# A change to a kernel

A Trainium2 kernel in Tile. Each change is traced through the code before it is run; then its result is given, and at the end why.

## The inputs

From the reference program:

~~~python
D_MODEL = 1024
BATCH = 1
SEQ = 1024
DEPTH = 1
NSA_HEADS = 8
NSA_KV_GROUPS = 2
NSA_GROUP = NSA_HEADS // NSA_KV_GROUPS
NSA_HEAD_DIM = 64
ROPE_DIM = NSA_HEAD_DIM // 4
ROPE_THETA = 500000.0
CMP_BLOCK = 32
CMP_STRIDE = 16
CMP_HIDDEN = 256
SLC_BLOCK = 64
SLC_TOPK = 16
WINDOW = 512
Q_BLOCK = 128
RET_HEADS = 4
RET_QK_DIM = 128
RET_V_DIM = 256
RET_CHUNK = 128
RET_ROPE_THETA = 10000.0
D_FF = 2816
CONV_WIDTH = 3
EPS = 1e-6
NEG = -1e30
NSA_Q_W = NSA_HEADS * NSA_HEAD_DIM
NSA_KV_W = NSA_KV_GROUPS * NSA_HEAD_DIM
RET_QK_W = RET_HEADS * RET_QK_DIM
RET_V_W = RET_HEADS * RET_V_DIM
IN_SPLITS = (NSA_Q_W, 6 * NSA_KV_W, 3 * NSA_HEADS, RET_QK_W, RET_QK_W, RET_V_W, RET_V_W, 2 * D_MODEL)
IN_PROJ_W = sum(IN_SPLITS)
kernel_name = 'hybrid_nsa_retention_convffn'
_drawn_inputs = setup_inputs
def setup_inputs(seed: int = 0) -> dict:
    key = jax.random.key(seed)
    ks = jax.random.split(key, 20)
    f32 = jnp.float32
    L = DEPTH
    def nrm(k, shape, fan_in):
        return jax.random.normal(k, shape, f32) * (fan_in ** -0.5)
    def gain(k, shape):
        return 1.0 + 0.02 * jax.random.normal(k, shape, f32)
    return {
        'x': jax.random.normal(ks[0], (BATCH, SEQ, D_MODEL), f32),
        'norm_mix_w': gain(ks[1], (L, D_MODEL)),
        'w_in': nrm(ks[2], (L, D_MODEL, IN_PROJ_W), D_MODEL),
        'cmp_pe_k': 0.02 * jax.random.normal(ks[3], (L, CMP_BLOCK, NSA_HEAD_DIM), f32),
        'cmp_w1_k': nrm(ks[4], (L, CMP_BLOCK * NSA_HEAD_DIM, CMP_HIDDEN), CMP_BLOCK * NSA_HEAD_DIM),
        'cmp_w2_k': nrm(ks[5], (L, CMP_HIDDEN, NSA_HEAD_DIM), CMP_HIDDEN),
        'cmp_pe_v': 0.02 * jax.random.normal(ks[6], (L, CMP_BLOCK, NSA_HEAD_DIM), f32),
        'cmp_w1_v': nrm(ks[7], (L, CMP_BLOCK * NSA_HEAD_DIM, CMP_HIDDEN), CMP_BLOCK * NSA_HEAD_DIM),
        'cmp_w2_v': nrm(ks[8], (L, CMP_HIDDEN, NSA_HEAD_DIM), CMP_HIDDEN),
        'w_nsa_branch': nrm(ks[9], (L, NSA_Q_W, D_MODEL), NSA_Q_W),
        'ret_gn_w': gain(ks[10], (L, RET_HEADS, RET_V_DIM)),
        'w_ret_branch': nrm(ks[11], (L, RET_V_W, D_MODEL), RET_V_W),
        'w_mix_out': nrm(ks[12], (L, D_MODEL, D_MODEL), D_MODEL),
        'norm_ffn_w': gain(ks[13], (L, D_MODEL)),
        'w_ffn_up': nrm(ks[14], (L, D_MODEL, 2 * D_FF), D_MODEL),
        'ffn_conv_w': nrm(ks[15], (L, CONV_WIDTH, 2 * D_FF), CONV_WIDTH),
        'ffn_conv_b': 0.01 * jax.random.normal(ks[16], (L, 2 * D_FF), f32),
        'w_ffn_down': nrm(ks[17], (L, D_FF, D_MODEL), D_FF),
        'norm_final_w': gain(ks[18], (D_MODEL,)),
    }
def setup_inputs(seed=0):
    import zlib
    import numpy as np
    out = dict(_drawn_inputs(seed))
    spreads = {}
    factors = {'norm_mix_w': 3.577,
     'cmp_pe_k': 64.0,
     'cmp_pe_v': 64.0,
     'ret_gn_w': 8.0,
     'norm_ffn_w': 11.746,
     'ffn_conv_b': 24.031,
     'norm_final_w': 8.435}
    for name, (base, spread) in spreads.items():
        noise = np.random.default_rng([zlib.crc32(name.encode()), seed]).standard_normal(out[name].shape)
        drawn = base * np.exp(spread * noise) if base else spread * noise
        out[name] = jnp.asarray(drawn.astype(out[name].dtype))
    for name, factor in factors.items():
        out[name] = (out[name] * factor).astype(out[name].dtype)
    return out
~~~

## The kernel

This version passes the check below. Parts that the changes do not touch are left out, as marked.

~~~python
import heapq
from contextlib import ExitStack
import numpy as np
import concourse.bass as bass
import concourse.tile as tile
from concourse import mybir
from concourse._compat import with_exitstack
F32 = mybir.dt.float32
F32R = mybir.dt.float32r
BF = mybir.dt.bfloat16
AF = mybir.ActivationFunctionType
OP = mybir.AluOpType
AX = mybir.AxisListType
PSUM = bass.MemoryType.PSUM
P = 128
D = 1024
S = 1024
NT = S // P
KT = D // P
H = 8
G = 2
HG = H // G
DH = 64
ROT = 16
NCMP = 63
RH = 4
DK = 128
DV = 256
DFF = 2816
FT = DFF // P
EPS = 1e-6
# ... lines 32 to 39 left out
def _constants():
# ... lines 41 to 43 left out
    diff = (i[None, :] - i[:, None]).astype(f)
    scale = f(DK) ** f(-0.5)
# ... lines 46 to 66 left out
PE, ACT, DVE, POOL = (mybir.EngineType.PE, mybir.EngineType.Activation, mybir.EngineType.DVE, mybir.EngineType.Pool)
MARG = 0.5
DMA = "dma"
# ... lines 70 to 72 left out
class Plan:
# ... lines 74 to 79 left out
        before = len(self.taken[r]) - self.size[r]
        return before < 0 or (r, self.taken[r][before]) in self.dropped
    def step(self, engine, cost, rank, emit, after=(), take=(), drop=()):
        self.steps.append((engine, cost, rank, emit, [x for x in after if x is not None], tuple(take), tuple(drop)))
        return len(self.steps) - 1
    def run(self):
        users = {}
        left = []
        for n, (_, _, _, _, after, _, _) in enumerate(self.steps):
# ... lines 89 to 100 left out
        while todo:
            moved = True
            while moved:
                moved = False
                for e, pool in pools.items():
# ... lines 106 to 117 left out
                    _, cost, _, emit, _, take, drop = self.steps[n]
# ... lines 119 to 138 left out
def hybrid_block(ctx: ExitStack, tc: tile.TileContext, a, c, out):
    nc = tc.nc
    const = ctx.enter_context(tc.tile_pool(name="const", bufs=1))
    wraw = ctx.enter_context(tc.tile_pool(name="wraw", bufs=2))
    wpool = ctx.enter_context(tc.tile_pool(name="wpool", bufs=5))
    def f32(ap):
        return ap.bitcast(F32)
    def split(hi, lo, src, engine=None):
        nc.scalar.activation(hi, src, AF.Copy)
        (engine or nc.vector).tensor_tensor(lo, src, f32(hi), OP.subtract)
    def bcast_rows(ap, n):
        return bass.AP(tensor=ap.tensor, offset=ap.offset, ap=[[0, P], [1, n]])
    class Weights:
# ... lines 152 to 163 left out
        def fetch(self):
            raw = wraw.tile([P, 2, 512], F32, name="wr")
            at, r0 = 0, (self.k0 + 2 * len(self.raw)) * P
# ... lines 167 to 171 left out
        def high(self):
            hi = self.pools[0].tile([P, 2, 512], F32R, name="wh", tag=self.pools[2])
            nc.scalar.activation(hi[:, :, :self.n], self.raw[len(self.hi)], AF.Copy)
            self.hi.append(hi)
        def low(self):
            lo = self.pools[1].tile([P, 2, 512], F32R, name="wl", tag=self.pools[3])
# ... lines 178 to 180 left out
        def at(self, part, kt, c0, n):
# ... lines 182 to 206 left out
    def rstd_of(pool, v):
        return list(rstd_steps(pool, v))[-1]
    def mean_square(pool, parts, junk):
        ss = pool.tile([P, len(parts)], F32, name="ss", bufs=2)
        for i, (x, j) in enumerate(zip(parts, junk)):
            nc.scalar.activation(j, x, AF.Square, scale=D ** -0.5, accum_out=ss[:, i:i + 1])
            yield
        v = pool.tile([P, 1], F32, name="rs_v", bufs=2)
        nc.vector.tensor_scalar(v, ss[:, 0:1], EPS, ss[:, 1:2] if len(parts) > 1 else 0.0, op0=OP.add, op1=OP.add)
        yield v
    def normed(pool, xt, gain, dst, n=1):
# ... lines 218 to 222 left out
    def transposed_split(psum, src, hi, lo, t, nk=KT, tag="tp"):
# ... lines 224 to 229 left out
    def mm3(ps, stat, mov, nk, first=True, last=True, more=False):
        n = 0
        for kt in range(nk):
            for sp, mp in ((0, 0), (0, 1), (1, 0)):
                nc.tensor.matmul(ps, stat(sp, kt), mov(mp, kt), start=(first and n == 0),
                                 stop=(last and n == 3 * nk - 1), skip_group_check=more)
                n += 1
# ... lines 237 to 243 left out
    dram = ctx.enter_context(tc.tile_pool(name="dram", bufs=1, space=bass.MemoryType.DRAM))
    bigs = ctx.enter_context(ExitStack())
    big = bigs.enter_context(tc.tile_pool(name="big", bufs=8, side="right"))
# ... lines 247 to 259 left out
    psA = nsa.enter_context(tc.tile_pool(name="psA", bufs=3, space=PSUM))
    kvw = Weights(w_in, 0, KT, [(C_KV, 512)], late=True)
    with tc.tile_pool(name="n1", bufs=2, side="right") as n1:
# ... lines 263 to 279 left out
    later = []
    def proj(w, n, evac, tag="mm", pool=None, other=iter(()), cuts=(0, KT), keep=0, pairs=False):
        last = NT - 2 if pairs else NT
# ... lines 283 to 297 left out
    def rope16(x, t, n, pool):
# ... lines 299 to 301 left out
        t1 = pool.tile([P, n, ROT], F32, name=f"rt1_{n}", bufs=2)
        t2 = pool.tile([P, n, ROT], F32, name=f"rt2_{n}", bufs=2)
# ... lines 304 to 308 left out
    def k_store(b, t, ps):
# ... lines 310 to 314 left out
        def turn():
# ... lines 316 to 318 left out
            at = t * P + (64 if b == "s" else 0)
# ... lines 320 to 344 left out
    cp = nsa.enter_context(tc.tile_pool(name="cmp", bufs=1, side="right"))
    def compress():
        for i, x in enumerate("kv"):
# ... lines 348 to 363 left out
            for g in range(G):
                k2 = big.tile([P, S], F32, name="k2", tag="big")
                for t0 in range(0, NT, 4):
# ... lines 367 to 373 left out
                    lo = 1 if t0 == 0 else 0
                    nc.scalar.activation(k2[0:DH, t0 * P:t0 * P + 512], pk[0:DH], AF.Copy)
                    nc.vector.tensor_copy(k2[DH:, t0 * P - 1 + lo:t0 * P + 511], pk[DH:, lo:])
                src = bass.AP(tensor=k2.tensor, offset=k2.offset, ap=[list(k2.ap[0]), [2, 16], [16, NCMP]])
# ... lines 378 to 381 left out
            ph = psA.tile([P, 512], F32, name="cm", bufs=2)
# ... lines 383 to 434 left out
        for _ in steps:
# ... lines 436 to 438 left out
    ap_ = att2.enter_context(tc.tile_pool(name="attn", bufs=2, side="right"))
# ... lines 440 to 442 left out
    def mm3t(ps, w, n0, act, nk, halves=(0, 1)):
# ... lines 444 to 451 left out
    LEAD = 4
    def queries(t, g, rank):
# ... lines 454 to 464 left out
        def low():
            nc.vector.tensor_tensor(box["l"], box["pq"], f32(box["h"]), OP.subtract)
# ... lines 467 to 469 left out
        a3 = plan.step(DVE, 0.6, rank, low, [a2], drop=[("pt", a1)])
        return box, a0, a3
    def scores(box, wait, t, g, bs, rank, last_pe):
# ... lines 473 to 477 left out
        nh = HG if width <= 256 else 2 if width <= 512 else 1
        per = min(HG, D // (nk * P)) if nk else HG
        left = lead + nk // 2 * P
        pitch, off = (64, 0) if not nk else (max(256, 512 // (nh // 2)), 0) if nh > 1 else (0, 512 - left)
# ... lines 482 to 486 left out
        held = {"sc": [], "prc": [], "prob": [], "st": []}
        for h0 in range(0, HG, nh):
            tl = {}
            def score(h, tl=tl, h0=h0):
                if h == h0:
                    tl["sc"] = psS.tile([P, 1024], F32, name="sc")
                if h == 0:
                    x = ap_.tile([P, 2, 2, HG], F32, name="st", bufs=6)
# ... lines 495 to 498 left out
                if nk and h % per == 0:
                    stat["pr", h] = big.tile([P, D], F32, name="big")
                out = tl["sc"][:, off + (h - h0) * pitch:]
                if edge:
                    blk = kT["w"][:, g, :].rearrange("p (k c) -> p k c", c=P)[:, lo_t:]
                    at = [(0, 2 * P, blk[:, 0:nk:nk - 1]), (2 * P, (nk - 2) * P, blk[:, 1:nk - 1])]
                else:
                    mov = kT["w"][:, g] if bs == (2,) else kT["s"][:, g, 64 - lead:]
                    cuts = [0, width] if nh > 1 else [0, left, width]
                    at = [(c0, c1 - c0, mov[:, c0:c1]) for c0, c1 in zip(cuts, cuts[1:])]
                for c0, n, mov in at:
                    for q in (box["h"], box["l"]):
                        nc.tensor.matmul(out[:, c0:c0 + n], q[:, h, :], mov, start=(q is box["h"]),
                                         stop=(q is box["l"]))
            def top(b, h, tl=tl, h0=h0):
                n = size[b]
                if b == 0:
                    probs[0][h] = stat["pc"][:, h * 64:h * 64 + 64]
                    mask = mcmp[:, 8 * (NT - 1 - t):8 * (NT - 1 - t) + 64]
# ... lines 518 to 521 left out
                at = off + (h - h0) * pitch + (lead if b else 0)
                nc.vector.tensor_tensor_reduce(probs[b][h], tl["sc"][:, at:at + n], mask, -1.0, 3e38, OP.add, OP.min,
                                               stat["nm", b][:, h:h + 1])
            def exp(b, h, h0=h0):
                nc.scalar.activation(probs[b][h], probs[b][h], AF.Exp, scale=-1.0, bias=stat["nm", b][:, h:h + 1],
                                     accum_out=stat["w", b][:, h:h + 1])
# ... lines 528 to 531 left out
            def norm(h, b, h0=h0):
                nc.vector.tensor_scalar(probs[b][h], probs[b][h], stat["w", b][:, h:h + 1], None, op0=OP.mult)
# ... lines 534 to 536 left out
            st = []
            for h in range(h0, h0 + nh):
                take = ["sc"] if h == h0 else []
                if h == 0:
                    take.append("st")
                if 0 in bs and h == 0:
                    take.append("prc")
                if nk and h % per == 0:
                    take.append("prob")
                st.append(plan.step(PE, max(2 * width / 2400, 0.22), rank, lambda h=h, f=score: f(h),
                                    [wait, last_pe] + st[-1:], take=take))
                for r in take:
                    held[r].append((r, st[-1]))
            last_pe = st[-1]
            todo = [(b, h) for h in range(h0, h0 + nh) for b in bs]
            m = None
            mine = {b: [] for b in bs}
            for b, h in todo:
                m = plan.step(DVE, 0.07 + 0.00104 * size[b], rank, lambda b=b, h=h, f=top: f(b, h), [st[-1], m],
                              drop=held["sc"][-1:] if (b, h) == todo[-1] else [])
                exps.append(plan.step(ACT, 0.22 + 0.00086 * size[b], rank, lambda b=b, h=h, f=exp: f(b, h),
                                      [m] + exps[-1:]))
                mine[b].append(exps[-1])
                if b == 0:
                    ends[0][h] = exps[-1]
            if nk:
                b = bs[-1]
                r = plan.step(DVE, 0.3, rank, lambda h0=h0, b=b, f=weight: f(b, h0, nh), mine[b])
                for h in range(h0, h0 + nh):
# ... lines 566 to 570 left out
        made = {b: (probs[b], ends[b], order if b else [0],
                    held["prob" if b else "prc"] + held["st"] * (b == bs[-1])) for b in bs}
        return made, last_pe
    pairs = [(x, g) for t in range(NT // 2) for g in range(G) for x in (t, NT - 1 - t)]
# ... lines 575 to 578 left out
    for t, g in pairs:
        box, asked, wait = queries(t, g, j - LEAD - 3)
        acc = {}
        done = {}
        for b in range(3):
            if b not in done:
                both = b == 0 and 64 + (t + 1) * P <= 1024
                made, prev = scores(box, wait, t, g, (0, 1) if both else (b,), j - LEAD, prev)
                done.update(made)
            probs, ends, order, held = done[b]
            nk, lo_t = len(order), max(0, t - 4) if b == 2 else 0
            vals = vhl["s" if b == 1 else "w"]
            for k in range(nk):
# ... lines 592 to 598 left out
                def high(bx=bx, rows=rows):
                    bx["h"], bx["l"] = (ap_.tile([P, HG, P], F32R, name=x) for x in ("ph", "pl"))
                    nc.scalar.activation(bx["h"][:rows], bx["pt"][:rows], AF.Copy)
                def low(bx=bx, rows=rows):
                    nc.vector.tensor_tensor(bx["l"][:rows], bx["pt"][:rows], f32(bx["h"][:rows]), OP.subtract)
                def product(part, start, stop, bx=bx, rows=rows, v=v, acc=acc):
                    if start:
                        acc["pv"] = psB.tile([P, HG * P], F32, name="pv")
                    nc.tensor.matmul(acc["pv"], v, bx[part][:rows].rearrange("p h q -> p (h q)"), start=start,
                                     stop=stop)
                head = b == 0
                tail = b == 2 and k == nk - 1
                c0 = plan.step(PE, 0.44, j, turn, ends + [chain], take=["pt"],
                               drop=held if k == nk - 1 else [])
                chain = c0
                c1 = plan.step(ACT, 0.48, j, high, [c0], take=["p"])
                c2 = plan.step(DVE, 0.6, j, low, [c1], drop=[("pt", c0)])
                c3 = plan.step(PE, 0.216, j - 0.5, lambda f=product, s=head: f("h", s, False), [c1, last_pv],
                               take=["pv"] if head else [])
                begun = c3 if head else begun
                last_pv = plan.step(PE, 0.216, j - 0.5, lambda f=product, e=tail: f("l", False, e), [c2, c3],
                                    drop=[("p", c1)] + ([("q", asked)] if tail else []))
                j += 1
        def shift(acc=acc):
            pvv = acc["pv"].rearrange("p (j two q) -> p j two q", two=2, q=P)
            acc["lo"] = ap_.tile([P, 2, P], F32, name="lo", bufs=1)
            nc.scalar.activation(acc["lo"][0:DH], pvv[DH:, :, 0, :], AF.Copy)
            nc.scalar.activation(acc["lo"][DH:], pvv[0:DH, :, 1, :], AF.Copy)
        def fold(acc=acc, t=t, g=g):
            pvv = acc["pv"].rearrange("p (j two q) -> p j two q", two=2, q=P)
            o = oa[:, t, 2 * g:2 * g + 2, :]
            nc.vector.tensor_add(o[0:DH], pvv[0:DH, :, 0, :], acc["lo"][0:DH])
            nc.vector.tensor_add(o[DH:], pvv[DH:, :, 1, :], acc["lo"][DH:])
        d0 = plan.step(ACT, 0.53, j - 1, shift, [last_pv])
        plan.step(DVE, 0.68, j - 1, fold, [d0], drop=[("pv", begun)])
    INF = 1e6
    last = None
    held = None
    for ch in range(4):
        slots = [-1, -2, -3, -4] if ch == 0 else []
        w = gw0 if ch == 0 else Weights(w_in, 0, KT, [(C_MG + ch * 512, 512)], engine=nc.gpsimd, late=True)
        conv = []
        for _ in range(4 if ch else 0):
            held = plan.step(DMA, 1.5, -INF, w.fetch, [held], take=["wr"])
            e0 = plan.step(ACT, 0.95, -INF, w.high, [held], take=["w"])
            conv.append(plan.step(POOL, 2.4, -INF, w.low, [e0], drop=[("wr", held)]))
            slots.append(e0)
        for i in range(4):
            for half in range(2):
                fx = {}
                n = 0
                for kt in range(KT):
                    for sp, mp in ((0, 0), (0, 1), (1, 0)):
                        def mul(fx=fx, n=n, kt=kt, sp=sp, mp=mp, i=i, half=half, w=w):
                            if n == 0:
                                fx["ps"] = psF.tile([P, 512], F32, name="fill")
                            nc.tensor.matmul(fx["ps"], w.at(sp, kt, i * P, P),
                                             hT[mp][:, kt, half * 512:half * 512 + 512],
                                             start=(n == 0), stop=(n == 3 * KT - 1))
                        done = i == 3 and half == 1 and n % 6 == 5
                        last = plan.step(PE, 0.216, j * (ch * 8 + i * 2 + half + n / 24) / 32, mul,
                                         [last] + ([conv[kt // 2]] if conv else []),
                                         take=["fill"] if n == 0 else [], drop=[("w", slots[kt // 2])] if done else [])
                        begun = begun if n else last
                        n += 1
                def evac(fx=fx, ch=ch, i=i, half=half):
                    sg = ap_.tile([P, 512], F32, name="sg", bufs=1)
                    nc.scalar.activation(sg, fx["ps"], AF.Copy)
                    nc.sync.dma_start(gate_d[ch * 4 + i][:, half * 512:half * 512 + 512], sg)
                plan.step(ACT, 0.48, -INF, evac, [last], drop=[("fill", begun)])
# ... lines 669 to 673 left out
    big2 = bigs.enter_context(tc.tile_pool(name="big2", bufs=8, side="right"))
    ret = ExitStack()
    rp = ret.enter_context(tc.tile_pool(name="ret", bufs=1, side="right"))
    psM = ret.enter_context(tc.tile_pool(name="psM", bufs=3, space=PSUM))
    psR = ret.enter_context(tc.tile_pool(name="psR", bufs=2, space=PSUM))
    o_r = [big2.tile([P, D], F32, name="big2") for _ in range(NT)]
    rope = rp.tile([P, 2, NT, DK // 2], F32, name="rope128")
# ... lines 681 to 688 left out
    nc.sync.dma_start(gnw, bcast_rows(a["ret_gn_w"][0], RH * DV))
# ... lines 690 to 693 left out
    def parts(src, name):
        out = [rp.tile(list(src.shape), F32R, name=f"{name}{i}", bufs=2) for i in range(2)]
        split(*out, src)
        return out
    def mm3h(ps, stat, mov, h, first, last):
        for n, (sp, mp) in enumerate(((0, 0), (0, 1), (1, 0))):
            nc.tensor.matmul(ps[:, h, :], stat[sp][:, h, :], mov[mp][:, h, :], start=(first and n == 0),
                             stop=(last and n == 2))
    ws = [pair_weights(0), pair_weights(1)]
    nxt = next(ws[0])
    for p in range(2):
        heads = range(2 * p, 2 * p + 2)
        qkb = [big.tile([P, 2, 4, DK], F32, name="qk", tag="big") for _ in range(NT // 2)]
        qk = [qkb[t // 2][:, t % 2] for t in range(NT)]
        def evac_qk(t, ps):
# ... lines 709 to 711 left out
            t1 = rp.tile([P, 4, 2, DK // 2], F32, name="t1")
            t2 = rp.tile([P, 4, 2, DK // 2], F32, name="t2")
            nc.vector.tensor_mul(t1, v, cs)
            nc.vector.tensor_mul(t2, v[:, :, ::-1, :], sn)
            o = qk[t].rearrange("p n (two r) -> p n two r", two=2)
            nc.vector.tensor_sub(o[:, :, 0, :], t1[:, :, 0, :], t2[:, :, 0, :])
            nc.vector.tensor_add(o[:, :, 1, :], t1[:, :, 1, :], t2[:, :, 1, :])
# ... lines 719 to 722 left out
        stats = rp.tile([P, NT, 2, 6], F32, name="stats")
        mv = rp.tile([P, NT, 2, 2], F32, name="mv")
        state = rp.tile([P, 2, DV], F32, name="state")
        states = []
        ch = [{} for _ in range(NT)]
        def turn(t):
            pt = psR.tile([P, 4, P], F32, name="rt")
# ... lines 730 to 732 left out
            nc.scalar.activation(ch[t]["qkT"], pt, AF.Copy)
        def inner(t):
            qkT = ch[t].pop("qkT")
# ... lines 736 to 745 left out
        def values(t, ps):
            v = big.tile([P, 2, 2, DV], F32R, name="v", tag="big")
            split(v[:, 0], v[:, 1], ps.rearrange("p (h e) -> p h e", h=2))
            ch[t]["v"] = (v[:, 0], v[:, 1])
            if t < NT - 1:
                kd = [rp.tile([P, 2, DK], F32R, name=f"kd{i}") for i in range(2)]
                for h in range(2):
                    k, dec = qk[t][:, 2 + h, :], kdec[:, 2 * p + h:2 * p + h + 1]
                    nc.scalar.activation(kd[0][:, h, :], k, AF.Copy, scale=dec)
                    nc.vector.scalar_tensor_tensor(kd[1][:, h, :], k, dec, f32(kd[0][:, h, :]), op0=OP.mult,
                                                   op1=OP.subtract)
                ch[t]["kd"] = kd
        def outer(t):
# ... lines 759 to 766 left out
            nc.scalar.activation(o_r[t][:, c0:c0 + 512], po.rearrange("p h e -> p (h e)"), AF.Copy)
            if t < NT - 1:
# ... lines 769 to 771 left out
                for h in range(2):
                    if t:
                        nc.vector.scalar_tensor_tensor(state[:, h, :], state[:, h, :], CHUNK_DECAY[heads[h]],
                                                       pst[:, h, :], op0=OP.mult, op1=OP.add)
# ... lines 776 to 778 left out
                split(*both, state)
                states.append(both)
        def chunk(t, ps):
            nxt_t = range(0, 2) if t == 0 else range(t + 1, min(t + 2, NT))
# ... lines 783 to 790 left out
        def finish():
            outer(NT - 1)
            var = rp.tile([P, NT * 2], F32, name="var")
            nc.vector.tensor_scalar(var, mv[:, :, :, 1].rearrange("p t h -> p (t h)"), EPS, None, op0=OP.add)
            norm["rs"] = rstd_of(rp, var)
            norm["nb"] = rp.tile([P, NT * 2], F32, name="nb")
            nc.vector.scalar_tensor_tensor(norm["nb"], mv[:, :, :, 0].rearrange("p t h -> p (t h)"), -1.0, norm["rs"],
                                           op0=OP.mult, op1=OP.mult)
        proj(cur, 512, chunk, pool=psM)
        later.append(finish)
        cur = nxt
        nxt = next(ws[1]) if p == 0 else None
        if p == 1:
            oaT = [[], []]
            for k in range(4):
                for part in range(2):
                    oaT[part].append(big.tile([P, NT, P], F32R, name="oaT", tag="big"))
                split(oaT[0][k], oaT[1][k], oa[:, :, k, :])
        def evac_g(t, ps):
            sg = rp.tile([P, 512], F32, name="t1")
            nc.scalar.activation(sg, ps, AF.Silu)
            nc.vector.tensor_mul(sg, sg, gnw[:, c0:c0 + 512])
            for h in range(2):
                o = o_r[t][:, c0 + h * DV:c0 + (h + 1) * DV]
                j = t * 2 + h
                nc.scalar.activation(o, o, AF.Identity, scale=norm["rs"][:, j:j + 1],
# ... lines 817 to 826 left out
    mp = ms.enter_context(tc.tile_pool(name="map", bufs=1, side="right"))
    pss_ = ExitStack()
    ps2 = pss_.enter_context(tc.tile_pool(name="ps2", bufs=2, space=PSUM))
    ps1 = pss_.enter_context(tc.tile_pool(name="ps1", bufs=4, space=PSUM))
    def gated(j):
        m = mp.tile([P, S], F32, name=f"ma{j % KT}" if j < KT else "gb", bufs=1 if j < KT else 3)
        nc.sync.dma_start(m, gate_d[j])
        nc.scalar.activation(m, m, AF.Sigmoid)
        return m
    ma, mh, ml = [], [], []
    ort = ExitStack()
    op_ = ort.enter_context(tc.tile_pool(name="ort", bufs=1))
    orT = tuple(op_.tile([P, KT, S], F32R, name=f"orT{i}") for i in range(2))
    for ch in range(2):
        nx = Weights(w_a, 0, 4, [(512, 512)]) if ch == 0 else Weights(w_b, 0, KT, [(0, 512)])
        for i in range(4):
            m = gated(ch * 4 + i)
            ps = ps2.tile([P, S], F32, name="mm2")
            for half in range(2):
                mm3(ps[:, half * 512:half * 512 + 512], lambda part, kt: gw.at(part, kt, i * P, P),
                    lambda part, kt: oaT[part][kt][:, half * 4:half * 4 + 4, :].rearrange("p t q -> p (t q)"), 4)
            nc.vector.tensor_mul(m, ps, m)
            ma.append(m)
            transposed_split(ps1, o_r[ch * 4 + i], *orT, ch * 4 + i)
        gw = nx
    with ort:
        craw = wraw.tile([P, 2, 512], F32, name="wr").rearrange("p a b -> p (a b)")
        for i in range(4):
            src = a["ffn_conv_b"][0] if i == 3 else a["ffn_conv_w"][0, i]
            nc.sync.dma_start(craw[:2 * FT, i * P:(i + 1) * P], src.rearrange("(f p) -> f p", p=P))
        pc = ps1.tile([P, 4, P], F32, name="tp")
        for i in range(4):
            nc.tensor.transpose(pc[:, i, :2 * FT], craw[:2 * FT, i * P:(i + 1) * P], ident[:2 * FT, :2 * FT])
        nc.vector.tensor_copy(cw, pc[:, :, :2 * FT])
        for ch in range(2):
            nx = Weights(w_b, 0, KT, [(512, 512)]) if ch == 0 else Weights(w_mix, 0, KT, [(0, 512)])
            for i in range(4):
                j = ch * 4 + i
                m = gated(KT + j)
                ps = ps2.tile([P, S], F32, name="mm2")
                mm3t(ps, gw, i * P, orT, KT)
                nc.vector.tensor_mul(m, ps, m)
                nc.vector.tensor_add(m, m, ma[j])
                mhj = big2.tile([P, S], F32R, name="mh", tag="big2")
                mlj = big.tile([P, S], F32R, name="ml", tag="big")
                split(mhj, mlj, m)
                mh.append(mhj)
                ml.append(mlj)
            gw = nx
    ms.close()
    pss_.close()
    psX = ctx.enter_context(tc.tile_pool(name="psX", bufs=8, space=PSUM, reuse_waits="tile"))
    def bank():
        return psX.tile([P, 512], F32, name="f")
    ups = ExitStack()
    cbp = ups.enter_context(tc.tile_pool(name="cb", bufs=1))
    bh, bl = ({k: cbp.tile([P, 4, 512], F32R, name=f"{part}{k}") for k in ("11", "21", "22")} for part in ("bh", "bl"))
    x1_d = [[dram.tile([P, 512], F32, name=f"x1_{t}_{n}") for n in range(2)] for t in range(NT)]
    w_dn = a["w_ffn_down"][0]
    mix = ExitStack()
    mx = mix.enter_context(tc.tile_pool(name="mix", bufs=1))
    gain2 = mx.tile([P, D], F32, name="gain2")
    nc.sync.dma_start(gain2, bcast_rows(a["norm_ffn_w"][0], D))
    merged = (mh, ml)
    def mo(ps, t, k0, k1):
        mm3(ps, lambda part, kt: merged[part][k0 + kt][:, t * P:(t + 1) * P],
            lambda part, kt: gw.at(part, k0 + kt, 0, 512), k1 - k0, k0 == 0, k1 == KT)
    x1 = [[None, None] for _ in range(NT)]
    low = {}
    def piece(t, h):
        at = slice((t % 4) * P, (t % 4) * P + P)
        got = []
        for kh in range(2):
            pt = psX.tile([P, 4, P], F32, name="f")
            for i in range(4):
                nc.tensor.transpose(pt[:, i, :], h[kh][:, i * P:(i + 1) * P], ident)
            full = mx.tile([P, 4, P], F32, name="pc", bufs=16)
            nc.scalar.activation(full, pt, AF.Copy)
            if t < 4 or kh:
                k = ("21" if kh else "11") if t < 4 else "22"
                nc.scalar.activation(bh[k][:, :, at], pt, AF.Copy)
                nc.vector.tensor_tensor(bl[k][:, :, at], pt, f32(bh[k][:, :, at]), OP.subtract)
            got.append(full)
        low[t] = got
# ... lines 911 to 920 stand in the diff
        pair = []
        for t in range(NT):
            x1[t][ch] = mx.tile([P, 512], F32, name="x1", bufs=9)
            nc.sync.dma_start(x1[t][ch], a["x"][0, t * P:(t + 1) * P, ch * 512:ch * 512 + 512])
            if not pair:
                pair = [bank() for _ in range(2 if t == NT - 2 or t == ch == 0 else 1)]
                for k in range(0, KT, 2):
                    for i, ps in enumerate(pair):
                        mo(ps, t + i, k, k + 2)
            ps = pair.pop(0)
            nc.vector.tensor_add(x1[t][ch], ps, x1[t][ch])
            if ch == 1:
                h = [mx.tile([P, 512], F32, name="h", bufs=3) for _ in range(2)]
                *_, v = mean_square(mx, x1[t], h)
                r = rstd_of(mx, v)
                for n in range(2):
                    nc.vector.scalar_tensor_tensor(h[n], x1[t][n], r, gain2[:, n * 512:n * 512 + 512], op0=OP.mult,
                                                   op1=OP.mult)
                    nc.sync.dma_start(x1_d[t][n], x1[t][n])
                if waiting:
                    piece(*waiting.pop())
                waiting.append((t, h))
        gw = nx
# ... lines 944 to 984 stand in the diff
        p = parts2(s, nc.vector)
        w["s1"], w["s2"] = ([x[:, i] for x in p] for i in range(2))
        s2 = c4()
        nc.vector.tensor_sub(s2[:, 0], g[:, 0], v[:, 0])
        nc.vector.tensor_sub(s2[:, 1], g[:, 1], s[:, 1])
# ... lines 990 to 997 stand in the diff
        mm3(ps, lambda part, kt: w[part][:, kt * P:(kt + 1) * P], lambda part, kt: (bh, bl)[part][k][:, kt, :], 4,
            first, last, not first)
    def conv(src, f):
        y = c4().rearrange("p a b -> p (a b)")
        nc.scalar.activation(y, src, AF.Identity, scale=cw[:, 2, f:f + 1], bias=cw[:, 3, f:f + 1])
        nc.vector.scalar_tensor_tensor(y[:, 1:], src[:, :S - 1], cw[:, 1, f:f + 1], y[:, 1:], op0=OP.mult, op1=OP.add)
        nc.vector.scalar_tensor_tensor(y[:, 2:], src[:, :S - 2], cw[:, 0, f:f + 1], y[:, 2:], op0=OP.mult, op1=OP.add)
        return y
    def start_up(w):
        x = bank()
        prod(x, w["a11"], "11")
        p1 = c2()
        nc.scalar.activation(p1, x, AF.Copy)
        return x, p1
    def up(f, w, begun=None):
        x, p1 = begun or start_up(w)
        y = bank()
        prod(y, w["s2"], "t2")
        u2 = c2()
        nc.vector.tensor_add(u2, y, p1)
        q = bank()
        prod(q, w["s3"], "t3")
        u3 = c2()
        nc.vector.tensor_add(u3, q, u2)
        z = bank()
        prod(z, w["s1"], "t1")
        cg, cv = c4(), c4()
        nc.vector.tensor_add(cv[:, 1], z, u3)
        if not begun:
            prod(x, w["a12"], "21", False, True)
        nc.scalar.activation(cg[:, 0], x, AF.Copy)
        prod(q, w["a22"], "t4", False, True)
        nc.vector.tensor_add(cv[:, 0], q, u2)
        prod(z, w["s4"], "22", False, True)
        nc.vector.tensor_add(cg[:, 1], z, u2)
        yg = conv(cg.rearrange("p a b -> p (a b)"), f)
# ... lines 1034 to 1185 stand in the diff
_LAYOUT = {"w_ffn_up": _up_layout}
_OUT = ((1, S, D), "float32")
def kernel(**inputs):
    import concourse.bacc as _bacc
    from concourse.bass_utils import run_bass_kernel_spmd as _run
    nc = _bacc.Bacc("TRN2", target_bir_lowering=False, num_devices=1, dynamic_dma_scratch_size=1024)
    arrays = {}
    def given(name, v):
        v = np.ascontiguousarray(v)
        arrays[f"in_{name}"] = v
        return nc.dram_tensor(f"in_{name}", v.shape, mybir.dt.from_np(v.dtype), kind="ExternalInput").ap()
    a = {k: given(k, _LAYOUT.get(k, lambda v: v)(v)) for k, v in inputs.items()}
    c = {k: given("c_" + k, v) for k, v in _constants().items()}
    out = nc.dram_tensor("out", _OUT[0], F32, kind="ExternalOutput").ap()
    with tile.TileContext(nc) as tc:
        hybrid_block(tc, a, c, out)
    r = _run(nc, [arrays], core_ids=[0])
    return r.results[0]["out"]
~~~

## The check

Each version is built for the chip and then run in the instruction-level simulator with its race detector on. The run must end, and the outputs must be finite and agree with the reference within bounds. A version can fail by a data race, a semaphore race, a deadlock, NaN or inf, wrong values, a read of memory that it has not written, or a refusal by the build. The simulator fills memory that was never written with NaN and refuses most reads of bytes that still belong to an earlier tile. Tile gives a tile its slot at its first write; tiles of one tag take their slots in the order in which the code first writes them, while other ready work may be reordered; a deadlock over slots is found when the kernel is built.

## Change 1, to the kernel above

~~~diff
--- before.py
+++ after.py
@@ -911,10 +911,11 @@
         if t < 4:
             return
         (b11, b21), (b12, b22) = low[t - 4], low[t]
+        side = nc.vector if t == NT - 1 else nc.gpsimd
         nc.vector.tensor_tensor(b11, b12, b11, OP.subtract)
-        nc.gpsimd.tensor_tensor(b12, b22, b12, OP.subtract)
+        side.tensor_tensor(b12, b22, b12, OP.subtract)
         nc.vector.tensor_tensor(b22, b22, b11, OP.subtract)
-        nc.gpsimd.tensor_tensor(b21, b21, b22, OP.subtract)
+        side.tensor_tensor(b21, b21, b22, OP.subtract)
     waiting = []
     for ch in range(2):
         nx = Weights(w_mix, 0, KT, [(512, 512)]) if ch == 0 else None
@@ -944,41 +945,42 @@
     bigs.close()
     tp = ExitStack()
     tpp = tp.enter_context(tc.tile_pool(name="tp", bufs=1, side="right", reuse_waits="tile"))
-    for k in ("t1", "t2", "t3", "t4"):
+    for k in ("t2", "t3", "t1", "t4"):
         bh[k], bl[k] = (tpp.tile([P, 4, 512], F32R, name=f"{part}{k}") for part in ("bh", "bl"))
-    def sums(t):
-        at = slice((t - 4) * P, (t - 3) * P)
-        (t1, t4), (t3, t2) = low[t - 4], low[t]
-        for k, x, e in (("t2", t2, nc.gpsimd), ("t3", t3, nc.vector), ("t1", t1, nc.vector), ("t4", t4, nc.gpsimd)):
-            split(bh[k][:, :, at], bl[k][:, :, at], x, e)
-    for t in range(4, NT - 1):
-        sums(t)
+    def sums(tiles):
+        for k, i, n in (("t2", 0, 1), ("t3", 0, 0), ("t1", 4, 0), ("t4", 4, 1)):
+            for t in tiles:
+                at = slice((t - 4) * P, (t - 3) * P)
+                split(bh[k][:, :, at], bl[k][:, :, at], low[t - i][n])
+    sums(range(4, NT - 1))
     piece(*waiting.pop())
-    sums(NT - 1)
+    sums([NT - 1])
     mix.close()
-    cpool = ups.enter_context(tc.tile_pool(name="cp", bufs=7, reuse_waits="tile"))
-    c2p = ups.enter_context(tc.tile_pool(name="c2", bufs=14, reuse_waits="tile"))
+    cpool = ups.enter_context(tc.tile_pool(name="cp", bufs=9, reuse_waits="tile"))
+    c2p = ups.enter_context(tc.tile_pool(name="c2", bufs=12, reuse_waits="tile"))
     def c4():
         return cpool.tile([P, 2, 512], F32, name="c4")
     def c2(dtype=F32):
         return c2p.tile([P, 512], dtype, name="c2")
-    act_d = [[dram.tile([P, 512], F32, name=f"act{f}_{n}") for n in range(2)] for f in range(FT)]
-    def parts2(src, engine, cnt=2):
+    act_d = [dram.tile([P, 2, 512], F32, name=f"act{f}") for f in range(FT)]
+    HT = FT // 2
+    s_d, t_d = ([dram.tile([HT, P, 512], F32, name=f"{x}{i}") for i in range(4)] for x in "st")
+    def parts2(src, engine):
         hi = wpool.tile([P, 2, 512], F32R, name="wh")
         lo = wpool.tile([P, 2, 512], F32R, name="wl")
-        nc.scalar.activation(hi[:, :cnt], src[:, :cnt], AF.Copy)
-        engine.tensor_tensor(lo[:, :cnt], src[:, :cnt], f32(hi[:, :cnt]), OP.subtract)
+        split(hi, lo, src, engine)
         return hi, lo
-    def up_weights(f):
-        raw = []
-        for i in range(2):
-            r = wraw.tile([P, 2, 512], F32, name="wr")
-            nc.sync.dma_start(r.rearrange("p a b -> p (a b)"), a["w_ffn_up"][f][:, i * 1024:(i + 1) * 1024])
-            raw.append(r)
-        (g, v) = raw
-        w = {}
+    def raw_up(f, i):
+        r = wraw.tile([P, 2, 512], F32, name="wr")
+        nc.sync.dma_start(r.rearrange("p a b -> p (a b)"), a["w_ffn_up"][f][:, i * 1024:(i + 1) * 1024])
+        return r
+    def first_weights(f):
+        g = raw_up(f, 0)
         p = parts2(g, nc.gpsimd)
-        w["a11"], w["a12"] = ([x[:, i] for x in p] for i in range(2))
+        return {k: [x[:, i] for x in p] for i, k in enumerate(("a11", "a12"))}, g
+    def other_weights(f, w, g=None):
+        v = raw_up(f, 1)
+        g = g or raw_up(f, 0)
         s = c4()
         nc.vector.tensor_add(s[:, 0], v[:, 0], v[:, 1])
         nc.vector.tensor_sub(s[:, 1], s[:, 0], g[:, 0])
@@ -990,8 +992,7 @@
         p = parts2(s2, nc.vector)
         w["s3"], w["s4"] = ([x[:, i] for x in p] for i in range(2))
         hi, lo = c2(F32R), c2(F32R)
-        nc.scalar.activation(hi, v[:, 1], AF.Copy)
-        nc.gpsimd.tensor_tensor(lo, v[:, 1], f32(hi), OP.subtract)
+        split(hi, lo, v[:, 1], nc.gpsimd)
         w["a22"] = [hi, lo]
         return w
     def prod(ps, w, k, first=True, last=True):
@@ -1034,152 +1035,168 @@
         nc.scalar.activation(yg, yg, AF.Silu)
         yv = conv(cv.rearrange("p a b -> p (a b)"), FT + f)
         nc.vector.tensor_mul(yg, yg, yv)
-        for n in range(2):
-            nc.sync.dma_start(act_d[f][n], yg[:, n * 512:n * 512 + 512])
+        yg = yg.rearrange("p (a b) -> p a b", b=512)
+        nc.sync.dma_start(act_d[f], yg)
+        return yg
+    def t_sums(j):
+        x, y = c4(), c4()
+        for r, k in ((x, j), (y, HT + j)):
+            nc.sync.dma_start(r.rearrange("p a b -> p (a b)"), w_dn[k * P:(k + 1) * P, :])
+        nc.vector.tensor_sub(x[:, 0], x[:, 1], x[:, 0])
+        nc.vector.tensor_sub(x[:, 1], y[:, 1], x[:, 1])
+        nc.vector.tensor_sub(y[:, 1], y[:, 1], x[:, 0])
+        nc.vector.tensor_sub(y[:, 0], y[:, 0], y[:, 1])
+        for i, r in ((0, x[:, 0]), (2, x[:, 1]), (1, y[:, 1]), (3, y[:, 0])):
+            nc.sync.dma_start(t_d[i][j], r)
+    def s_sums(j, z):
+        x, y = c4(), c4()
+        nc.sync.dma_start(x, act_d[j])
+        nc.vector.tensor_add(y[:, 0], x[:, 1], z[:, 1])
+        nc.vector.tensor_sub(y[:, 1], y[:, 0], x[:, 0])
+        nc.vector.tensor_sub(x[:, 0], x[:, 0], x[:, 1])
+        nc.vector.tensor_sub(x[:, 1], z[:, 0], y[:, 1])
+        for i, r in ((0, y[:, 0]), (1, y[:, 1]), (2, x[:, 0]), (3, x[:, 1])):
+            nc.sync.dma_start(s_d[i][j], r)
     uw = {}
     begun = {}
-    LEAD = 2
+    LEAD = 5
     for f in range(LEAD):
-        uw[f] = up_weights(f)
+        uw[f], _ = first_weights(f)
         begun[f] = start_up(uw[f])
-    for f in range(LEAD):
         prod(begun[f][0], uw[f]["a12"], "21", False, True)
+    def weights(f):
+        if f in uw:
+            return other_weights(f, uw.pop(f))
+        return other_weights(f, *first_weights(f))
+    nx = weights(0)
     for f in range(FT):
-        if f + 1 < FT and f + 1 not in uw:
-            uw[f + 1] = up_weights(f + 1)
-        up(f, uw.pop(f), begun.pop(f, None))
+        w, nx = nx, weights(f + 1) if f + 1 < FT else None
+        z = up(f, w, begun.pop(f, None))
+        if 1 <= f <= HT:
+            t_sums(f - 1)
+        if f >= HT:
+            s_sums(f - HT, z)
     tp.close()
     ups.close()
-    HT = FT // 2
     STEPS = [(j, min(2, HT - j)) for j in range(0, HT, 2)]
-    rp_ = ctx.enter_context(tc.tile_pool(name="act", bufs=16, side="right", reuse_waits="tile"))
-    stp = ctx.enter_context(tc.tile_pool(name="st", bufs=12, reuse_waits="tile"))
-    cpool = ctx.enter_context(tc.tile_pool(name="dp", bufs=7, reuse_waits="tile"))
-    c2p = ctx.enter_context(tc.tile_pool(name="d2", bufs=14, reuse_waits="tile"))
-    small = ctx.enter_context(tc.tile_pool(name="small", bufs=1, reuse_waits="tile"))
-    gain3 = c4().rearrange("p a b -> p (a b)")
-    nc.sync.dma_start(gain3, bcast_rows(a["norm_final_w"], D))
-    kept = {}
-    def load_act(tile_, kh, sh, j, n):
-        for i in range(n):
-            nc.sync.dma_start(tile_[:, i], act_d[kh * HT + j + i][sh])
-        return tile_
-    def held(kh, sh, j, n):
-        if (kh, sh, j) not in kept:
-            r = rp_.tile([P, 2, 512], F32, name="act") if len(kept) < 16 else c4()
-            kept[kh, sh, j] = load_act(r, kh, sh, j, n)
-        return kept[kh, sh, j]
-    def raw_w(kh, nh, j, n):
-        r = wraw.tile([P, 2, 512], F32, name="wr")
-        r0 = (kh * HT + j) * P
-        nc.sync.dma_start(r[:, :n], w_dn[r0:r0 + n * P, nh * 512:nh * 512 + 512].rearrange("(k p) n -> p k n", p=P))
-        return r
-    def diff(x, y, n, engine, out=None):
-        out = c4() if out is None else out
-        engine.tensor_tensor(out[:, :n], x[:, :n], y[:, :n], OP.subtract)
-        return out
-    S2, T2 = {}, {}
-    def store(which, i):
-        if i not in which:
-            which[i] = stp.tile([P, 2, 512], F32, name="st")
-        return which[i]
-    def p1_ops(i, j, n):
-        return held(0, 0, j, n), raw_w(0, 0, j, n)
-    def p2_ops(i, j, n):
-        r = c4()
-        return load_act(r, 1, 0, j, n), raw_w(1, 0, j, n)
-    def p5_ops(i, j, n):
-        s, t = store(S2, i), store(T2, i)
-        x, y = held(0, 1, j, n), held(1, 1, j, n)
-        nc.gpsimd.tensor_tensor(s[:, :n], x[:, :n], y[:, :n], OP.add)
-        y, x = raw_w(0, 0, j, n), raw_w(0, 1, j, n)
-        return s, diff(x, y, n, nc.vector, t)
-    def p6_ops(i, j, n):
-        s, t = store(S2, i), store(T2, i)
-        nc.gpsimd.tensor_tensor(s[:, :n], s[:, :n], held(0, 0, j, n)[:, :n], OP.subtract)
-        x = raw_w(1, 1, j, n)
-        return s, diff(x, t, n, nc.vector, t)
-    def p3_ops(i, j, n):
-        r = load_act(c4(), 1, 0, j, n)
-        return diff(r, store(S2, i), n, nc.gpsimd, r), raw_w(1, 1, j, n)
-    def p7_ops(i, j, n):
-        s = diff(held(0, 0, j, n), held(0, 1, j, n), n, nc.gpsimd)
-        y, x = raw_w(0, 1, j, n), raw_w(1, 1, j, n)
-        return s, diff(x, y, n, nc.vector, x)
-    def p4_ops(i, j, n):
-        r = raw_w(1, 0, j, n)
-        return held(1, 1, j, n), diff(r, store(T2, i), n, nc.vector, r)
-    def down(ps, ops, first, last, tail=0):
-        done = []
-        for i, (j, n) in enumerate(STEPS):
-            s, t = ops(i, j, n)
-            ph, th = parts2(s, nc.gpsimd if i % 2 else nc.vector, n), parts2(t, nc.vector, n)
-            done.append((i, n, ph, th))
-            if i >= len(STEPS) - tail - 1:
-                if i < len(STEPS) - 1:
-                    continue
-            for q in range(4):
-                for i_, n_, a_, b_ in done:
-                    mm3(ps[q], lambda part, k: a_[part][:, k, q * P:(q + 1) * P], lambda part, k: b_[part][:, k, :], n_,
-                        first and i_ == 0, last and i_ == len(STEPS) - 1, not first)
-            done = []
-    xs = {}
-    def x_of(t, n):
-        if (t, n) not in xs:
-            xs[t, n] = c2()
-            nc.sync.dma_start(xs[t, n], x1_d[t][n])
-        return xs[t, n]
-    def add_to(dst, src, engine=None):
-        (engine or nc.vector).tensor_tensor(dst, src, dst, OP.add)
-    def final(t):
-        x = [xs.pop((t, n)) for n in range(2)]
-        junk = c4()
-        *_, v = mean_square(small, x, [junk[:, n] for n in range(2)])
-        r = rstd_of(small, v)
+    NS = len(STEPS)
+    raws = ctx.enter_context(tc.tile_pool(name="raws", bufs=3, side="right", reuse_waits="tile"))
+    sparts = ctx.enter_context(tc.tile_pool(name="sparts", bufs=3, side="right", reuse_waits="tile"))
+    xp = ctx.enter_context(tc.tile_pool(name="xp", bufs=1, reuse_waits="tile"))
+    W = {"b11": (0, 0), "b21": (1, 0), "b22": (1, 1)}
+    A = {"a11": (0, 0), "a12": (1, 0), "a22": (1, 1)}
+    def prepared(sk, tk, j, n):
+        s, t = raws.tile([P, 2, 512], F32, name="rs"), raws.tile([P, 2, 512], F32, name="rt")
+        if sk in A:
+            kh, sh = A[sk]
+            for i in range(n):
+                nc.sync.dma_start(s[:, i], act_d[kh * HT + j + i][:, sh])
+        else:
+            nc.sync.dma_start(s[:, :n], s_d[int(sk[1]) - 1][j:j + n].rearrange("k p n -> p k n"))
+        if tk in W:
+            kh, nh = W[tk]
+            r0 = (kh * HT + j) * P
+            src = w_dn[r0:r0 + n * P, nh * 512:nh * 512 + 512].rearrange("(k p) n -> p k n", p=P)
+        else:
+            src = t_d[int(tk[1]) - 1][j:j + n].rearrange("k p n -> p k n")
+        nc.sync.dma_start(t[:, :n], src)
+        got = []
+        for x, pool, names in ((s, sparts, ("sh", "sl")), (t, wpool, ("wh", "wl"))):
+            p = [pool.tile([P, 2, 512], F32R, name=k) for k in names]
+            split(p[0][:, :n], p[1][:, :n], x[:, :n])
+            got.append(p)
+        return got
+    x1 = {}
+    def fetch_x(t, n):
+        x1[t, n] = xp.tile([P, 512], F32, name=f"x{t}{n}")
+        nc.sync.dma_start(x1[t, n], x1_d[t][n])
+    def add_to(t, n, src):
+        nc.vector.tensor_tensor(x1[t, n], src, x1[t, n], OP.add)
+    gain3 = xp.tile([P, D], F32, name="gain3")
+    def scaled(t, n, r, engine):
+        x, c = x1[t, n], slice(n * 512, n * 512 + 512)
+        if engine is nc.scalar:
+            nc.scalar.activation(x, x, AF.Copy, scale=r)
+        else:
+            nc.vector.scalar_tensor_tensor(x, x, r, gain3[:, c], op0=OP.mult, op1=OP.mult)
+        nc.sync.dma_start(out[0, t * P:(t + 1) * P, c], x)
+    def squares(t, n, ss):
+        junk = xp.tile([P, 512], F32, name="junk", bufs=2)
+        nc.scalar.activation(junk, x1[t, n], AF.Square, scale=D ** -0.5, accum_out=ss[:, n:n + 1])
+    def rstd(ss):
+        v = xp.tile([P, 1], F32, name="rs_v", bufs=2)
+        nc.vector.tensor_scalar(v, ss[:, 0:1], EPS, ss[:, 1:2], op0=OP.add, op1=OP.add)
+        return rstd_of(xp, v)
+    ss = {t: xp.tile([P, 2], F32, name=f"ss{t}") for t in range(NT)}
+    p1 = []
+    def gained(t):
+        squares(t, 1, ss[t])
+        nc.vector.tensor_mul(x1[t, 1], x1[t, 1], gain3[:, 512:])
+    def done_1(q, b):
+        p1.append(xp.tile([P, 512], F32, name=f"p1{q}"))
+        nc.scalar.activation(p1[q], b, AF.Copy)
+    def done_2(q, b):
+        add_to(q, 0, b)
+        for t, n in ((q, 1), (4 + q, 0), (4 + q, 1)):
+            add_to(t, n, p1[q])
+    def done_3(q, b):
+        add_to(q, 1, b)
+        squares(q, 0, ss[q])
+        squares(q, 1, ss[q])
+        r = rstd(ss[q])
         for n in range(2):
-            c = slice(n * 512, n * 512 + 512)
-            nc.vector.scalar_tensor_tensor(x[n], x[n], r, gain3[:, c], op0=OP.mult, op1=OP.mult)
-            nc.sync.dma_start(out[0, t * P:(t + 1) * P, c], x[n])
-    banks = [bank() for _ in range(4)]
-    down(banks, p1_ops, True, True)
-    u = []
-    for q in range(4):
-        u.append(c2())
-        nc.scalar.activation(u[q], banks[q], AF.Copy)
-    down(banks, p2_ops, False, True)
-    for q in range(4):
-        add_to(x_of(q, 0), banks[q])
-    banks = [bank() for _ in range(4)]
-    down(banks, p5_ops, True, True)
-    p5 = []
-    for q in range(4):
-        p5.append(c2())
-        nc.scalar.activation(p5[q], banks[q], AF.Copy)
-    banks = [bank() for _ in range(4)]
-    down(banks, p6_ops, True, True)
-    for q in range(4):
-        add_to(u[q], banks[q])
-    banks = [bank() for _ in range(4)]
-    down(banks, p3_ops, True, True)
-    for q in range(4):
-        x = x_of(q, 1)
-        add_to(x, banks[q])
-        add_to(x, u[q])
-        add_to(x, p5[q])
-        final(q)
-    banks = [bank() for _ in range(4)]
-    down(banks, p7_ops, True, True)
-    for q in range(4):
-        add_to(u[q], banks[q])
-        x = x_of(4 + q, 1)
-        add_to(x, p5[q])
-        add_to(x, u[q])
-        add_to(x_of(4 + q, 0), u[q])
-    banks = [bank() for _ in range(4)]
-    down(banks, p4_ops, True, True, tail=2)
-    for q in range(4):
-        add_to(x_of(4 + q, 0), banks[q])
-        final(4 + q)
+            scaled(q, n, r, nc.vector)
+    def done_7(q, b):
+        add_to(4 + q, 1, b)
+    def done_4(q, b):
+        add_to(4 + q, 0, b)
+        squares(4 + q, 0, ss[4 + q])
+        r = rstd(ss[4 + q])
+        scaled(4 + q, 1, r, nc.scalar)
+        scaled(4 + q, 0, r, nc.vector)
+    PRODUCTS = [("a11", "b11", "x", False, done_1, False), ("a12", "b21", "x", True, done_2, True),
+                ("s2", "t2", "y", False, lambda q, b: add_to(q, 1, b), True),
+                ("s1", "t1", "z", False, lambda q, b: add_to(4 + q, 1, b), True),
+                ("s3", "t3", "y", True, done_7, True), ("s4", "b22", "z", True, done_3, True),
+                ("a22", "t4", "y", True, done_4, False)]
+    units = [(i, j) for i in range(7) for j in range(NS)]
+    ready = {}
+    banks = {}
+    later = []
+    AHEAD = 2
+    TAIL = 3
+    for at, (i, j) in enumerate(units):
+        for x in units[at:at + AHEAD + 1]:
+            if x not in ready:
+                ready[x] = prepared(*PRODUCTS[x[0]][:2], *STEPS[x[1]])
+        if i == 0 and j == 2:
+            nc.sync.dma_start(gain3, bcast_rows(a["norm_final_w"], D))
+        if i < 2 and at >= 3 and len(x1) < 2 * NT:
+            for _ in range(2):
+                fetch_x(len(x1) // 2, len(x1) % 2)
+        _, _, name, onto, done, wait = PRODUCTS[i]
+        if j == 0 and not onto:
+            banks[name] = [bank() for _ in range(4)]
+        if i == 6 and j >= NS - TAIL:
+            if j < NS - 1:
+                continue
+            group = [(6, k) for k in range(NS - TAIL, NS)]
+        else:
+            group = [(i, j)]
+        for q in range(4):
+            b = banks[name][q]
+            for x in group:
+                (sh, tt) = ready[x]
+                mm3(b, lambda part, k: sh[part][:, k, q * P:(q + 1) * P], lambda part, k: tt[part][:, k, :],
+                    STEPS[x[1]][1], not onto and x[1] == 0, x[1] == NS - 1, onto)
+            if j == NS - 1 and not wait:
+                done(q, b)
+        if i == 6 and j < 4:
+            gained(4 + j)
+        if j < NS - 1 and later:
+            later.pop(0)()
+        if j == NS - 1 and wait:
+            later = [lambda q=q, d=done, b=banks[name][q]: d(q, b) for q in range(4)]
 def _up_layout(w):
     w = w[0].reshape(2, KT // 2, P, 2, FT, P)
     return np.ascontiguousarray(w.transpose(4, 2, 3, 0, 1, 5)).reshape(FT, P, 4 * 512)
~~~

### Trace

1. Hunks in order.
 - `side`: engine of two in-place subtractions of `low`, DVE for t = 7.
 - `t2,t3,t1,t4`, `sums(tiles)`: order and engine of the splits from `low` into `bh`/`bl`.
 - Pools `cp` 7→9, `c2` 14→12; `act_d` becomes 22 tiles `[P,2,512]`; new DRAM `s_d`, `t_d`, four `[11,P,512]` each.
 - `up_weights` becomes `raw_up`, `first_weights`, `other_weights`; tags `wr`, `wh`, `wl`, `c4`, `c2`.
 - `up` stores and returns `yg`; new `t_sums`, `s_sums`; `LEAD` 2→5, which raises the held PSUM banks.
 - Down phase rewritten: pools `raws`, `sparts`, `xp`; `PRODUCTS`, `units`, `later`, `TAIL`; PSUM banks `x`, `y`, `z`.

2. `side` and `sums`. The old unpacking gave t1 = `low[t-4][0]`, t4 = `low[t-4][1]`, t3 = `low[t][0]`, t2 = `low[t][1]`. The new tuples `("t2",0,1)`, `("t3",0,0)`, `("t1",4,0)`, `("t4",4,1)` give the same four. At t = 7, `at` is 384:512 and `piece` has run before `sums([NT - 1])`. All are fp32 tiles in SBUF, legal on DVE. Same values.

3. Space in the up phase. `cp` 9·4096 = 36864 and `c2` 12·2048 = 24576, together 61440 bytes. Around them stand `cb` 6·8192 = 49152, `tp` 65536, `wraw` 8192, `wpool` 40960: 225280 without the `const` pool, near the limit. The earlier moment with `mix` open holds the same four pools plus `gain2` 4096, `pc` 16·2048 = 32768, `x1` 9·2048 = 18432, `h` 3·2048 = 6144, which is 61440, plus its small tiles. That moment is unchanged and builds, so the new sum is no larger.

4. Does `LEAD = 5` exhaust banks or slots? Five `x` banks plus y, q, z of `up(0)` make 8 of 8; y, q, z and x0 are released inside `up(0)`. `c2`: five p1, two a22 pairs (weights 0 and 1), u2, u3 = 11 of 12. `wh`: five first parts are read by `prod(..., "a11")` and by the a12 product in the LEAD loop, so they come free before `weights(0)` needs them. For f ≥ 5 each f takes three `wh`, so the third of f+1 waits for the first part of f to come free, at the latest a11(f), released by `prod(x, w["a12"], "21", False, True)` in `up(f)`. That product needs banks and parts already held, and no `c4`. No cycle.

5. `c4` with 9 slots at f = 11: s and s2 of f = 12, cg, cv, yg, yv, then the `t_sums` pair and the `s_sums` pair. cg, cv, yv end at the final multiply; yg plus four sums tiles plus s, s2 is 7. It fits.

6. Sums, by value. `t_sums`: x = (b11,b12), y = (b21,b22). x0 = b12−b11 = t1; x1 = b22−b12 = t3; y1 = b22−t1 = t2; y0 = b21−t2 = t4. Stores to 0, 2, 1, 3 match. `s_sums`: x = (a11,a21), z = (a12,a22); y0 = a21+a22 = s1; y1 = s1−a11 = s2; x0 = a11−a21 = s3; x1 = a12−s2 = s4. Every overwritten half is read before. `t_sums` covers f−1 = 0..10 and `s_sums` f−11 = 0..10, so all 11 slabs are written before the down phase.

7. Products onto outputs. Bank x gives p1, then p1+p2 to (q,0). Bank y gives p6 to (q,1), p6+p7 to (4+q,1), p6+p7+p4 to (4+q,0). Bank z gives p5 to (4+q,1), p5+p3 to (q,1). With p1 added to three blocks by `done_2`, all four outputs are right. The onto products use start False on banks whose bits the first group set; the Trainium skill's PSUM page says such a matmul adds where the bit is set, and that reads by other engines leave the bits alone.

8. Banks: x 4, y 4, then z 4 at i = 3. `done_2` is popped in i = 2 at j = 0..3, so x is free before z. y is written again at i = 4, after its adds were popped in i = 3. Closed, provided every deferred call is popped; that is counted next.

9. `NS`: FT = 22, HT = 11, `range(0, 11, 2)` is 0,2,4,6,8,10, so NS = 6. `later` gets four lambdas at j = 5 of products 1 to 5. For i = 2..5 the pops fall at j = 0,1,2,3: four of four. For i = 6 the branch `if i == 6 and j >= NS - TAIL:` begins at j = 3, and `if j < NS - 1: continue` leaves the body at j = 3 and j = 4, ahead of the pop. At j = 5 `if j < NS - 1 and later` is false. So i = 6 pops only q = 0,1,2, and `done_3(3, b)` is never called. Nothing after the loop drains `later`.

10. Consequence: `scaled(3, n, r, nc.vector)` is in `done_3` alone, so rows 384..511 of `out` are never written.

11. Same `continue`, other line: `if i == 6 and j < 4: gained(4 + j)` runs for j = 0,1,2 and is skipped at j = 3. So `gained(7)` never runs; `squares(7, 1, ss[7])` is its only writer of `ss[7][:, 1:2]`, and x1[7,1] never gets its gain.

12. Who reads `ss[7][:, 1:2]`? At i = 6, j = 5, q = 3: `done_4` runs `squares(4 + q, 0, ss[4 + q])`, which writes column 0 only, then `r = rstd(ss[4 + q])`, whose `tensor_scalar(v, ss[:, 0:1], EPS, ss[:, 1:2], ...)` reads column 1. No instruction has written those four bytes per partition under this tile. `xp` lies in space freed by `ups`, so the bytes were likely another tile's before; otherwise they are NaN fill.

13. Remaining places. `fetch_x` runs at = 3..10, two each: 16 of 16, before `done_2` at unit 12. `gain3` is loaded at j = 2 of product 0. The tail group keeps units 3, 4, 5 in `sparts` (3 slots) and `wpool` (5 slots), and unit 2 is consumed before unit 5 needs a slot. No deadlock.

14. Ranking. The read of the unwritten column in `done_4(3)` is certain on every schedule, because its writer was never issued. It is met before the end, where the unwritten 128 output rows would show. The forecast is a refused read of unwritten or stale bytes at `ss[7]`; NaN in the output is the nearest alternative.

Verdict before the run: it reads memory that it has not written, or goes out of bounds (chance of passing: 2 in 100).

### Result

The version read memory that it had not written, or went out of bounds.

~~~text
RuntimeError: Attempt to read data for sbuf tensor ss7_13640 (id: 1863) accessed memory that's potentially conflicting with
  - bh11_9441 (line 883, id: 1258)
~~~

## Trying a fix

Steps 9 to 12 found this: `ss7_13640` is `ss[7]`, whose column 1 `gained(7)` never wrote; `bh11_9441` (line 883) is the closed `cb` tile still owning those bytes. A repair must let unit i = 6, j = 3 reach both `gained` and the pop, which also restores `done_3(3, b)`.

~~~diff
--- before.py
+++ after.py
@@ -1179,7 +1179,5 @@
             banks[name] = [bank() for _ in range(4)]
         if i == 6 and j >= NS - TAIL:
-            if j < NS - 1:
-                continue
-            group = [(6, k) for k in range(NS - TAIL, NS)]
+            group = [(6, k) for k in range(NS - TAIL, NS)] if j == NS - 1 else []
         else:
             group = [(i, j)]
~~~

With an empty group, j = 3 and 4 issue no matmul but reach the lines below: `gained(7)` runs at j = 3, before `done_4(3, b)` reads its column, and the fourth pop runs `done_3(3, b)`. The tail still gathers units 3 to 5 at j = 5, and no slot or bank is added. The remaining risk is a second fault in the rewritten up or down phase, hidden because the first run stopped at `ss7`; the sums and banks recount correctly. Chance of passing: 88 in 100.

The patched version passed the check.

The pass confirms that the read of column 1 was the fault met and that no further one stops this input. The patched version was not run on a chip. The patch cures the fault: `gained(7)` and `done_3(3, b)` are now issued at j = 3. It gives up no part of the change, and the three-unit tail stays. "A repair must let unit i = 6, j = 3 reach both" is too strong: both owed calls could also be issued at j = 5, ahead of `done_4(3, b)`.

## Why change 1 failed

The rule, that most reads of bytes still belonging to an earlier tile are refused, comes from the check's text, and that this read is one of them from the message. Before the change, the `continue` stood inside `down`, and the adds and `final` followed each call outside its loop. `mean_square` in `final` also wrote both columns just before they were read. By the code a chip would be harmed as well: tile 7 is scaled by a root taken over stale bytes, its right half lacks the gain, and rows 384 to 511 of `out` are never stored.

The trace in hindsight. The forecast before the first run was right, and by the real cause. Steps 9, 11 and 12 decided it, and they hold. The result settles step 12's alternative between another tile's bytes and NaN fill in favour of the first. The unstored output rows of step 10 did not show, because the refused read came first; the patched version stores them. Its pass also fits steps 3, 4, 5 and 13 on space and slots, as the patch touches none of them.

To carry over. When a loop both groups its last trips with a `continue` and hangs deferred calls or per-trip work below it, count the trips that reach those lines against the number of calls owed, and find the writer of every column the final step reads.
